# A change to a kernel

A Trainium2 kernel in raw Bass. Each change is traced through the code before it is run; then its result is given, and at the end why.

## The inputs

From the reference program:

~~~python
D_MODEL = 1024
BATCH = 1
SEQ = 1024
DEPTH = 1
DEC_BATCH = 8
DEC_SEQ = 4
PAST_LEN = 4096
PAGE_SIZE = 128
N_Q_HEADS = 8
N_KV_HEADS = 2
Q_PER_KV = N_Q_HEADS // N_KV_HEADS
HEAD_DIM = 64
ATTN_WIDTH = N_Q_HEADS * HEAD_DIM
KV_WIDTH = N_KV_HEADS * HEAD_DIM
CMP_BLOCK = 32
CMP_STRIDE = 16
CMP_RATIO = CMP_BLOCK // CMP_STRIDE
SLC_BLOCK = 64
N_SELECT = 16
WINDOW = 512
WIN_Q_BLOCK = 128
SLC_Q_BLOCK = 64
SSM_WIDTH = D_MODEL // 2
SSM_GROUP = 16
N_SSM_GROUPS = SSM_WIDTH // SSM_GROUP
SSM_STATE = 64
DT_MIN = 1e-3
DT_MAX = 1e-1
N_BUCKETS = 32
MAX_DISTANCE = 128
D_FF = 4 * D_MODEL
IN_SPLITS = (ATTN_WIDTH,) + (KV_WIDTH,) * 6 + (3 * N_Q_HEADS, SSM_WIDTH, D_MODEL, D_MODEL)
IN_WIDTH = sum(IN_SPLITS)
RMS_EPS = 1e-6
NEG_INF = -1e30
TINY = 1e-30
kernel_name = 'nsa_s5_parallel_hybrid_step'
~~~

The reference program's inputs, by name, type and shape:

~~~text
x_prompt: float32 [1, 1024, 1024]
x_sample: float32 [8, 4, 1024]
cache_k_cmp: float32 [1, 320, 128, 2, 64]
cache_v_cmp: float32 [1, 320, 128, 2, 64]
cache_k_slc: float32 [1, 320, 128, 2, 64]
cache_v_slc: float32 [1, 320, 128, 2, 64]
cache_k_win: float32 [1, 8, 512, 2, 64]
cache_v_win: float32 [1, 8, 512, 2, 64]
state_ssm_re: float32 [1, 8, 32, 64]
state_ssm_im: float32 [1, 8, 32, 64]
page_table: int32 [8, 32]
c_prompt: float32 [1, 1024]
c_sample: float32 [8, 1024]
rel_bias: float32 [32, 8]
w_ada: float32 [1, 1024, 6144]
b_ada: float32 [1, 6144]
g_norm_mix: float32 [1, 1024]
g_norm_mlp: float32 [1, 1024]
w_in: float32 [1, 1024, 3864]
cmp_pe: float32 [1, 2, 32, 64]
cmp_w1: float32 [1, 2, 32, 64, 64]
cmp_b1: float32 [1, 2, 64]
cmp_w2: float32 [1, 2, 64, 64]
ssm_lambda_re: float32 [1, 32, 64]
ssm_lambda_im: float32 [1, 32, 64]
ssm_log_dt: float32 [1, 32]
ssm_b_re: float32 [1, 32, 64, 16]
ssm_b_im: float32 [1, 32, 64, 16]
ssm_c_re: float32 [1, 32, 16, 64]
ssm_c_im: float32 [1, 32, 16, 64]
ssm_d: float32 [1, 512]
w_glu: float32 [1, 512, 512]
w_br_attn: float32 [1, 512, 1024]
w_br_ssm: float32 [1, 512, 1024]
w_out: float32 [1, 1024, 1024]
w_ff1: float32 [1, 1024, 4096]
w_ff2: float32 [1, 4096, 1024]
g_final: float32 [1024]
~~~

## The kernel

This version passes the check below. Parts that the changes do not touch are left out, as marked.

~~~python
from contextlib import ExitStack
import numpy as np
import concourse.bass as bass
from concourse import mybir
ALU = mybir.AluOpType
ACT = mybir.ActivationFunctionType
F32 = mybir.dt.float32
F32R = mybir.dt.float32r
I32 = mybir.dt.int32
U32 = mybir.dt.uint32
AXX = mybir.AxisListType.X
P = 128
D = 1024
KD = D // P
T = 1024
TB = T // P
NSEQ, TS = 8, 4
NS = NSEQ * TS
NT = T + NS
SL = NT // 3
HQ, G, R, HD = 8, 2, 4, 64
KVW = G * HD
# ... lines 23 to 25 left out
CHK = 16
# ... lines 27 to 29 left out
SG, SI, SP = 32, 16, 64
# ... lines 31 to 46 left out
def load_wait(eng, sem, n):
    eng.wait_ge(sem, 16 * n)
# ... lines 49 to 53 left out
    def sem(name):
        taken.append(nc.alloc_semaphore(name=f"{name}_{stage}"))
        return taken[-1]
# ... lines 57 to 63 left out
        mm = pe.matmul(out[g:g + 32, :], scT[:, k, :], w[:, k, :], start=(k < 4), stop=(k >= 4), skip_group_check=True)
# ... lines 65 to 67 left out
def stage_inputs(nc, e):
    NBLK = ADA_EARLY // 4
    with ExitStack() as c:
        sb = lambda n, s, d=F32: c.enter_context(nc.sbuf_tensor(n, s, d))
        sem = stage_semaphores(nc, c, "in")
# ... lines 73 to 84 left out
        x_loaded = [sem(f"x_loaded{i}") for i in range(TB + 1)]
# ... lines 86 to 89 left out
        sums_set, squared, root, rstd_set, rows_act, rows_dve, h_turned, amp_set, modulated, samples = (sem(n) for n in (
# ... lines 91 to 251 left out
def stage_ssm(nc, e):
# ... lines 253 to 255 left out
    with ExitStack() as c:
        sb = lambda n, s, d=F32: c.enter_context(nc.sbuf_tensor(n, s, d))
        sem = stage_semaphores(nc, c, "ssm")
# ... lines 259 to 278 left out
        M = sb("M", [P, H8, E1])
# ... lines 280 to 400 left out
        def _(pe):
# ... lines 402 to 515 left out
            for b in range(4):
                if b >= 2:
                    pe.wait_ge(S["y_gelu_done"], 2 * b - 2)
                for q in range(0, 8, 2):
                    j = 4 * b + q // 2
                    outs = [bank[4 + 2 * (b % 2) + h][:, q // 2 * P:(q // 2 + 1) * P] for h in range(2)]
# ... lines 522 to 530 left out
            for b in range(4):
                outs = [[bank[h][32 * i:32 * i + NSEQ, b * 64:(b + 1) * 64] for i in range(4)] for h in range(2)]
# ... lines 533 to 828 left out
def table_steps(nc, e, sb, sem):
# ... lines 830 to 847 left out
        for kv in range(2):
            sp.dma_start(perow[:, kv, :], e.cmp_pe[0, kv].rearrange("(a s) d -> a (s d)", s=2)).then_inc(cmp_rows_loaded, 16)
            sp.dma_start(b1row[:, kv, :], e.cmp_b1[:, kv, :]).then_inc(cmp_rows_loaded, 16)
        for kv in range(2):
# ... lines 852 to 891 left out
        for kv in range(2):
# ... lines 893 to 899 left out
        for kv in range(2):
# ... lines 901 to 918 left out
        for kv in range(2):
            dve.tensor_copy(e.cbias[:, kv:kv + 1], bank[6][0:HD, kv:kv + 1]).then_inc(cmp_bias_kept, 1)
    def rows(dve):
# ... lines 922 to 936 left out
def stage_project(nc, e):
    NK, NX = len(ROWS_OF), len(ROWS_OF) + R
    with ExitStack() as c:
        sb = lambda n, s, d=F32: c.enter_context(nc.sbuf_tensor(n, s, d))
        sem = stage_semaphores(nc, c, "proj")
# ... lines 942 to 946 left out
        rows = sb("rows", [P, 2, TB + 1, KVW])
# ... lines 948 to 951 left out
        w_hi, w_split, products, kept, turned, rows_kept, values_laid, ones_set = (sem(n) for n in (
# ... lines 953 to 1053 left out
        def _(act):
# ... lines 1055 to 1057 left out
            for x in range(NX):
                for s in range(3):
# ... lines 1060 to 1070 left out
                    ins.then_inc(kept, 1)
# ... lines 1072 to 1076 left out
        def _(dve):
            def weights_lo(x):
                dve.wait_ge(w_hi, x - 1)
                dve.tensor_tensor(wlo[:, x % 2], arena[:, x % 2], whi[:, x % 2], ALU.subtract).then_inc(w_split, 1)
# ... lines 1081 to 1101 left out
def stage_compress(nc, e):
    NPG = 2 * NSEQ
    NI = NPG + 2
    PR = 4
    NCK = [PAST // CHK] * PR + [T // CHK] * 2 + [PAST // CHK] * (NPG - PR)
    NH = [2] * PR + [1] * 2 + [2] * (NPG - PR)
# ... lines 1108 to 1110 left out
    with ExitStack() as c:
        sb = lambda n, s, d=F32: c.enter_context(nc.sbuf_tensor(n, s, d))
        sem = stage_semaphores(nc, c, "cmp")
# ... lines 1114 to 1121 left out
        w1hi = sb("w1_hi", [P, 2, 8, 2, HD], F32R)
        w1lo = nc.alloc_sbuf_tensor_at("w1_lo", [P, 2, 8, 2, HD], F32R, offset=e.at_w1)
# ... lines 1124 to 1131 left out
        rows = [x.rearrange("a b (c s) g d -> (a b c) (s g d)", s=CHK) for x in (e.cache_k_cmp, e.cache_v_cmp)]
# ... lines 1133 to 1136 left out
        def _(sp):
            for i, src in ((PR, e.p_k_cmp), (PR + 1, e.p_v_cmp)):
                sp.wait_ge(regrouped, done_by(i - 2))
                sp.dma_start(raw[i % 2][0:T // CHK, 0, :], src[0, 0].rearrange("(c s) g d -> c (s g d)", s=CHK)).then_inc(prompt_rows_landed[i % 2], 16)
# ... lines 1141 to 1145 left out
        def _(pool):
            def gather(i):
                n, kv = page(i) // 2, i % 2
                if i >= 3:
                    pool.wait_ge(regrouped, done_by(i - 2))
                for half in range(2):
                    col = 2 * n + half
                    pool.indirect_dma_start(raw[i % 2][:, half, :], None, rows[kv],
                                            bass.IndirectOffsetOnAxis(ap=e.rowidx[:, col:col + 1], axis=0)).then_inc(pages_landed[i % 2], 16)
# ... lines 1155 to 1170 left out
        def _(pe):
            def second(i):
                kv, C = i % 2, NCK[i]
                pe.wait_ge(hidden_done, i + 1)
                if i >= 2:
                    pe.wait_ge(outputs_kept, i - 1)
# ... lines 1177 to 1187 left out
            def turn(i, b):
                m = min(NCK[i], P)
                y, half, sp2 = first[i] + b, b % NH[i], b // NH[i]
                if b == 0 and i == 0:
                    pe.wait_ge(e.first_regrouped, 2)
                elif b == 0:
# ... lines 1194 to 1203 left out
            for b in range(4 * NH[0]):
                turn(0, b)
            pe.wait_ge(hidden_cleared, 1)
            for i in range(NI):
                C, kv = NCK[i], i % 2
                if i < 2:
                    pe.wait_ge(w1_split, i + 1)
# ... lines 1211 to 1213 left out
                for sp in range(8):
                    if sp % 2 == 0:
                        pe.wait_ge(lo_kept, first[i] + (sp // 2 + 1) * NH[i])
                    hi, lo = (w[:, kv, sp, :, :].rearrange("p j e -> p (j e)") for w in (w1hi, w1lo))
# ... lines 1218 to 1223 left out
                    if i + 1 < NI and NH[i + 1] == 1 and sp % 2 == 1:
                        turn(i + 1, sp // 2)
                    if i + 1 < NI and NH[i + 1] == 2 and sp % 2 == 1:
# ... lines 1227 to 1231 left out
        def move(i, b, dst):
            m, half, sp2 = min(NCK[i], P), b % NH[i], b // NH[i]
# ... lines 1234 to 1237 left out
        def _(act):
            def keep_hi(i, b):
                act.wait_ge(turned, first[i] + b + 1)
                if i >= 1 and b % NH[i] == 0:
                    act.wait_ge(pairs_done, 4 * (i - 1) + b // NH[i] + 1)
                src, to = move(i, b, xhi)
                act.activation(to, src, ACT.Copy).then_inc(hi_kept, 1)
            def keep_low(i):
                C = NCK[i]
                act.wait_ge(pairs_done, 4 * (i + 1))
                if i >= 1:
                    act.wait_ge(sums_done, i)
                act.activation(low[:, 0:G * C], bank[4 + i % 2][HD:P, 0:G * C], ACT.Copy).then_inc(low_kept, 1)
            def hidden(i):
# ... lines 1252 to 1261 stand in the diff
                if i >= 2:
                    keep_low(i - 2)
                n = 4 * NH[i] if i < NI else 0
                for b in range(n):
                    keep_hi(i, b)
# ... lines 1267 to 1274 left out
        def _(dve):
            def keep_lo(i, b):
                dve.wait_ge(hi_kept, first[i] + b + 1)
                src, to = move(i, b, xlo)
                dve.tensor_tensor(to, src, move(i, b, xhi)[1], ALU.subtract).then_inc(lo_kept, 1)
            def sums(i):
                C = NCK[i]
# ... lines 1282 to 1286 left out
            def keep(i):
                n, kv, C = page(i) // 2, i % 2, NCK[i]
# ... lines 1289 to 1292 left out
                elif i == PR + 1:
                    for g in range(G):
                        ins = dve.tensor_copy(e.vcp[:, 2 * g * HD:(2 * g + 1) * HD], o[0:C, g * HD:(g + 1) * HD])
                elif kv == 0:
                    ins = dve.tensor_copy(e.kcT[:, n, :], o[:, 0:C])
                else:
# ... lines 1299 to 1315 stand in the diff
                n = 4 * NH[i] if i < NI else 0
                if i >= 3:
                    keep(i - 3)
                for b in range(n):
                    if b == 0 and i >= 2:
                        sums(i - 2)
                    keep_lo(i, b)
# ... lines 1323 to 1339 left out
def stage_prompt(nc, e):
# ... lines 1341 to 1384 left out
    with ExitStack() as c:
        sb = lambda n, s, d=F32: c.enter_context(nc.sbuf_tensor(n, s, d))
        sem = stage_semaphores(nc, c, "prompt")
# ... lines 1388 to 1399 left out
        (gates_turned, gates_kept, scores_done, dve_chain, maxima_done, exps_done, reciprocals_done, scaled, cmp_scaled, turned, turned_kept,
         values_done, outputs_kept) = (sem(n) for n in (
# ... lines 1402 to 1458 left out
        def _(pe):
# ... lines 1460 to 1507 left out
            def values(chunk):
# ... lines 1509 to 1512 left out
                if br == CMP:
# ... lines 1514 to 1519 left out
                    mm.then_inc(values_done, 1)
# ... lines 1521 to 1528 left out
                if t1 == n:
                    mm.then_inc(values_done, 1)
# ... lines 1531 to 1550 left out
        def _(pool):
# ... lines 1552 to 1561 left out
            def queries_lo(o):
# ... lines 1563 to 1565 left out
                for g in range(G):
                    if g or o:
                        pool.wait_ge(q_lo, 2 * o + g)
                    pool.tensor_tensor(qlo[lanes[g], i], e.qT[lanes[g], :, q], qst[lanes[g], i, :, g, :], ALU.subtract).then_inc(q_lo, 1)
                pool.wait_ge(q_lo, 2 * (o + 1))
            def scale(u):
# ... lines 1572 to 1575 left out
                pool.tensor_scalar(p, p, rinv[:, k:k + 1], gT[:, qb, h:h + 1], ALU.mult, ALU.mult).then_inc(scaled, 1)
# ... lines 1577 to 1580 left out
            for u in range(NU):
# ... lines 1582 to 1584 left out
                if x in (4, 6) and o + 1 < TB:
                    pool.wait_ge(scaled, scaled_after(u))
                    (queries_hi, queries_lo)[x // 2 - 2](o + 1)
        @block.scalar
        def _(act):
            def copies(u):
                n = U[u][5] // HQ if is_cmp(u) else P
                for y in range(-(-tiles[u] // 4)):
# ... lines 1593 to 1596 left out
                    if is_cmp(u):
                        if u and y == 0:
                            act.wait_ge(values_done, finished[u // PER - 1, None, CMP])
                        dst = ptc[0:n, t0:t1, :]
                    else:
                        k = u // PER * R + (u % PER - 1) // 4
                        if k >= 2 and (u % PER - 1) % 4 == 0 and y == 0:
                            act.wait_ge(values_done, finished[(k - 2) // R, (k - 2) % R // 2, U[u][2]])
# ... lines 1605 to 1607 left out
            for s in range(NU + LAG + 5):
# ... lines 1609 to 1620 left out
                if v >= PER and v % PER == 4:
                    o = v // PER - 1
                    qb = QUERY_ORDER[o]
                    act.wait_ge(values_done, finished[o, R // 2 - 1, WND])
                    act.activation(e.oT[:, :, qb * P:(qb + 1) * P], outp(o).rearrange("p (r q) -> p r q", r=R), ACT.Copy).then_inc(outputs_kept, 1)
# ... lines 1626 to 1636 left out
        def _(dve):
# ... lines 1638 to 1648 left out
            def keys_lo(br, g):
                h = slice(g * HD, (g + 1) * HD)
                dve.tensor_tensor(klo[h, br, g, :], e.kT[h, br, 0:T], kst[h, br, g, :], ALU.subtract).then_inc(k_ready, 1)
            for g in range(G):
                keys_lo(0, g)
            def maxima(u):
                qb, r, br, g, lo, n = U[u]
                dve.wait_ge(scores_done, u + 1)
                if br == CMP:
                    w = n // HQ
                    c0 = max(0, 8 * qb - 9)
                    rows = cmp_score(u).rearrange("p g (r n) -> p g r n", r=R)
                    near = rows[:, :, :, c0:w]
                    link(dve.tensor_tensor(near, near, e.bc[:, :, c0 - (8 * qb - 9):16].rearrange("p (g r) c -> p g r c", g=G), ALU.add))
                    link(dve.tensor_reduce(cmax[:, :, :], rows, AXX, ALU.max))
                    dve.tensor_tensor(rows, rows, cmax[:, :, :].unsqueeze(3).to_broadcast([P, G, R, w]), ALU.subtract).then_inc(maxima_done, 1)
# ... lines 1665 to 1693 left out
            for s in range(NU + 1):
                if s < NU:
                    maxima(s)
                if s and is_cmp(s - 1):
# ... lines 1698 to 1705 stand in the diff
    W = PAST + NS
    BLK = 64
    NBK = PAST // BLK
    GRP = 9
    KG = GRP * M
    TCMP, TWIN, TSLC = 0, 2, 7
    QW = W // 4
    NTL = TSLC + 33
    with ExitStack() as c:
        sb = lambda n, s, d=F32: c.enter_context(nc.sbuf_tensor(n, s, d))
        sem = stage_semaphores(nc, c, "decode")
        ring_own = sb("ring", [P, NR - 1, CHK, KVW])
# ... lines 1718 to 1724 stand in the diff
        kt_flat = e.qT[:, :, :].rearrange("p r t -> p (r t)")[:, 0:8 * 512]
        kt = kt_flat.rearrange("p (s x) -> p s x", s=8)
        wt_front = kt_flat.rearrange("p (t x) -> p t x", x=P)
        wt = lambda t: wt_front[:, t, :] if t < NWK else wt_end[:, t - NWK, :]
        def window_slots(t, extra):
            flat = t[:, :, :].rearrange("p b x -> p (b x)")
            parts = [flat[:, 512 * i:512 * (i + 1)] for i in range(3)] + [extra]
# ... lines 1732 to 1749 stand in the diff
        first_halves = [sem(f"first_half_landed{i}") for i in range(M)]
        partial_maxima = sem("partial_maxima")
        mx = sb("mx", [P, NBAT, 4])
        parts_sum = sb("parts_sum", [P, NBAT, 4])
# ... lines 1754 to 1757 left out
        rows = [x.rearrange("a b (c s) g d -> (a b c) (s g d)", s=CHK) for x in (e.cache_k_slc, e.cache_v_slc)]
        fine_rows = e.cache_k_slc.rearrange("a b (c s) g d -> (a b c) (s g d)", s=CHK // 2)
        NG = -(-NTL // 4)
        NGA = NG // 2
        BY_ACT = (0, 2, 3)
        @block.sync
        def _(sp):
            def window(n, slots, landed, cache):
                sp.dma_start(slots[n % M], cache[0, n].rearrange("(p j) g d -> p j (g d)", j=4)).then_inc(landed[n % M], 16)
            for n in range(M):
                window(n, kwin, window_keys_landed, e.cache_k_win)
            sp.wait_ge(keys_turned, 5 * M)
            for n in range(M, 2 * M):
# ... lines 1771 to 1779 stand in the diff
            for s in range(2):
                for m in range(M):
                    pool.indirect_dma_start(ring[m][:, s * CHK // 2:(s + 1) * CHK // 2, :].rearrange("p s x -> p (s x)"), None, fine_rows,
                                            bass.IndirectOffsetOnAxis(ap=e.rowfine[:, s * M + m:s * M + m + 1], axis=0))\
                        .then_inc((first_halves, ring_landed)[s][m], 16)
            for x in range(M, NBAT * 16):
# ... lines 1786 to 1796 stand in the diff
        def _(pe):
            def keys(b, y):
                for m in range(M):
                    z = KG * b + M * y + m
                    if y == 0:
                        load_wait(pe, window_keys_landed[m], b + 1)
                    elif b == 0 and y == 1:
                        load_wait(pe, first_halves[m], 1)
                    elif (y - 1) % 4 == 0 or (b == 0 and y == 3):
                        x = 8 * b + (y - 1) // 4 * 4 + m
                        load_wait(pe, ring_landed[x % NR], x // NR + 1)
# ... lines 1808 to 1812 left out
                    for j in range(4):
                        src = kwin[m][:, j, :] if y == 0 else ring[4 * ((y - 1) // 4) + m][:, 4 * ((y - 1) % 4) + j, :]
# ... lines 1815 to 1825 left out
            def turn(b, y):
                if y >= 4:
                    if y % 2:
                        pe.wait_ge(turned_kept_dve, NGA * b + (y - 4) // 2 + 1)
                    else:
                        pe.wait_ge(turned_kept_act, NGA * b + (y - 4) // 2 + 1)
                for t in range(4 * y, min(4 * y + 4, NTL)):
                    if t < TWIN:
                        pe.wait_ge(weights_scaled[b], 1)
                        src = Sc[b][:, t * P:(t + 1) * P]
                    elif t < TSLC:
                        pe.wait_ge(weights_scaled[b], 2)
                        a = (t - TWIN) * P
                        src = Sw[b][:, a:min(a + P, WIN + NS)]
                    else:
                        pe.wait_ge(weights_scaled[b], 3 if t < TSLC + CHK else 4)
                        a = (t - TSLC) * P
                        src = Ss[b][:, a:min(a + P, W)]
                    mm = pe.transpose(bank[y % 4][0:src.shape[1], (t % 4) * P:(t % 4 + 1) * P], src, e.ident)
                mm.then_inc(weights_turned, 1)
            for b in range(NBAT):
                if b:
                    pe.wait_ge(first_scores_kept, b)
                for m in range(M):
                    n = M * b + m
                    pe.matmul(bank[4][32 * m:32 * m + 32, 0:256], e.qbd[:, n, :], e.kcT[:, n, :], start=True, stop=True)
# ... lines 1852 to 1854 left out
                mm.then_inc(first_scores_done, 1)
# ... lines 1856 to 1863 left out
            for b in range(NBAT):
                for y in range(NG):
                    turn(b, y)
                if b:
                    pe.wait_ge(outputs_kept, b)
                pe.wait_ge(turned_kept_act, NGA * (b + 1))
                pe.wait_ge(turned_kept_dve, NGA * (b + 1))
                def add(m, v, t, k=P, first=False):
                    return pe.matmul(bank[6][32 * m:32 * m + 32, 0:P], wt(t)[0:k, 32 * m:32 * m + 32], v, start=first, stop=False,
                                     skip_group_check=True)
                for half in range(2):
                    for m in range(M):
                        add(m, e.vc[:, M * b + m, half, :], TCMP + half, first=half == 0)
# ... lines 1877 to 1886 stand in the diff
                    for s in range(CHK):
# ... lines 1888 to 1895 stand in the diff
                    mm = add(m, e.vnew[:, 0, :], TSLC + 32, NS)
                mm.then_inc(values_done, 1)
                pe.wait_ge(rows_kept, b + 1)
                pe.transpose(bank[6][:, 0:P], orow[:, :], e.ident).then_inc(rows_turned, 1)
        def copy_turned(copy, b, y):
            ins = None
            t0, t1 = 4 * y, min(4 * y + 4, NTL)
            for lo, hi, k in ((t0, min(t1, TWIN + 4), P), (TWIN + 4, TWIN + 5, NS), (max(t0, TWIN + 5), min(t1, TSLC + 32), P), (TSLC + 32, TSLC + 33, NS)):
# ... lines 1904 to 1908 left out
        def _(act):
# ... lines 1910 to 1912 left out
            def part(b, i):
                act.wait_ge(maxima_done[b], 3)
                s = Ss[b][:, i * QW:(i + 1) * QW]
                act.activation(s, s, ACT.Exp, bias=st[:, b, 2:3], accum_out=parts_sum[:, b, i:i + 1]).then_inc(exps_done[b], 1)
            def keep_turned(b):
                for y in range(0, NG, 2):
                    act.wait_ge(weights_turned, NG * b + y + 1)
                    copy_turned(lambda d, s: act.activation(d, s, ACT.Copy), b, y).then_inc(turned_kept_act, 1)
            for b in range(NBAT):
# ... lines 1922 to 1939 left out
            act.wait_ge(values_done, 1)
            keep_turned(1)
            act.wait_ge(weights_turned, NBAT * NG)
# ... lines 1943 to 1945 left out
        def _(dve):
# ... lines 1947 to 1962 left out
            def first_scores(b):
                dve.wait_ge(first_scores_done, b + 1)
# ... lines 1965 to 1980 left out
            def evac(b, y):
# ... lines 1982 to 1986 left out
                elif y == 1:
                    dve.tensor_copy(Ss[b][:, 0:512], src).then_inc(scores_kept, 1)
                else:
                    tt(by_block(Ss[b][:, (y - 1) * 512:y * 512]), by_block(src), block_mask(b, y), ALU.add).then_inc(scores_kept, 1)
# ... lines 1991 to 2027 left out
            def partial_max(b, i):
                dve.wait_ge(scores_kept, GRP * b + 2 * i + 3)
                dve.tensor_reduce(mx[:, b, i:i + 1], Ss[b][:, (0, 1024, 2048, 3072, W)[i]:(0, 1024, 2048, 3072, W)[i + 1]], AXX, ALU.max).then_inc(partial_maxima, 1)
# ... lines 2031 to 2042 left out
            def keep_turned(b):
                for y in range(1, NG, 2):
                    dve.wait_ge(weights_turned, NG * b + y + 1)
                    copy_turned(dve.tensor_copy, b, y).then_inc(turned_kept_dve, 1)
            def outputs(b):
                dve.wait_ge(values_done, b + 1)
# ... lines 2049 to 2055 left out
                ins.then_inc(outputs_kept, 1)
# ... lines 2057 to 2095 left out
def weight_slots(sb, sem, tag):
    return (sb("wraw" + tag, [P, NRAW, WK, P]), sb("whi" + tag, [P, NSPLIT, WK, P], F32R), sb("wlo" + tag, [P, NSPLIT, WK, P], F32R),
            [sem(f"w_loaded{i}") for i in range(NRAW)], sem("w_hi"), sem("w_split"))
def split_weights_hi(act, x, wraw, whi, w_loaded, w_hi, used):
# ... lines 2100 to 2102 left out
    act.activation(whi[:, x % NSPLIT], wraw[:, x % NRAW], ACT.Copy).then_inc(w_hi, 1)
def split_weights_lo(pool, x, wraw, whi, wlo, w_hi, w_split):
    pool.wait_ge(w_hi, x + 1)
    pool.tensor_tensor(wlo[:, x % NSPLIT], wraw[:, x % NRAW], whi[:, x % NSPLIT], ALU.subtract).then_inc(w_split, 1)
# ... lines 2107 to 2111 left out
        mm = pe.matmul(out, whi[:, kw, :], xhi(kx), start=False, stop=(i == n - 1))
# ... lines 2113 to 2116 left out
def stage_tail(nc, e):
# ... lines 2118 to 2126 left out
    M = T - TOK[2]
    rows = lambda tb: P if tb < TB else NS
    groups = ((0, 1), (2, 3, 4), (5, 6, 7, 8))
    with ExitStack() as c:
        sem = stage_semaphores(nc, c, "tail")
# ... lines 2132 to 2155 left out
        xT = place(at_hi, [P, KD, NT])
        mixT = place(at_mix, [P, KD, NT])
        nhi, nlo = (place(o, [P, KD, NT + NSH], F32R) for o in (at_lo, at_mix))
        yrow = place(at_mix, [P, TB + 1, D])
        grow = place(at_mix + (TB + 1) * D * 4, [P, D])
        junk = place(at_mix + (TB + 2) * D * 4, [P, 4, 512])
        ssum = place(at_mix + (TB + 4) * D * 4, [P, 3, TB + 1])
# ... lines 2163 to 2172 stand in the diff
        bank = e.bank
        win = e.w_in[0].rearrange("(k p) n -> p k n", p=P)
        w1 = e.w_ff1[0].rearrange("(k p) n -> p k n", p=P)
        w2 = e.w_ff2[0].rearrange("(k p) n -> p k n", p=P)
# ... lines 2177 to 2183 left out
        def split_done(x):
            return (w_split, x) if x else (e.first_split, 1)
        def used(x):
            if x < OUT0:
                return products, 12 * (x // 3) + (6, 9, 12)[x % 3]
            if x < MLP0:
                return outs, 3 * (x - OUT0) + 3
# ... lines 2191 to 2195 left out
        def _(sp):
            for x in range(1, NLOAD):
                if x >= 2:
                    sp.wait_ge(*split_done(x - 2))
                if x == LAST - 3:
                    sp.wait_ge(ups, NQ * NU1)
# ... lines 2202 to 2208 stand in the diff
                    a = f * P
                    if j:
                        sp.dma_start(dst[:, :, :], win[:, :, (GA0, GS0)[j - 1] + a:(GA0, GS0)[j - 1] + a + P]).then_inc(landed, 16)
# ... lines 2212 to 2216 left out
                elif x < MLP0:
# ... lines 2218 to 2228 left out
            for g in groups:
                for tb in g:
# ... lines 2231 to 2233 left out
                    sp.dma_start(out, yrow[0:rows(tb), tb, :]).then_inc(e.y_stored[tb % 3], 16)
# ... lines 2235 to 2237 left out
        def _(pe):
# ... lines 2239 to 2241 left out
            def total(v):
                f, s = v // 3, v % 3
                pe.wait_ge(squared, v + 1)
                pe.matmul(bank[5 + s][:, 0:width(s)], e.ones, sqn[:, v % 2, 0:width(s)], start=(f == 0), stop=(f == KD - 1)).then_inc(summed, 1)
            def down(x, s):
# ... lines 2247 to 2253 left out
                elif u:
                    pe.wait_ge(root, u)
                gemm(bank[4 + u % 4][:, 0:width(s)], x, ahi, alo, tok(s), every).then_inc(downs, 1)
            def turn(i):
                tb, part = turns[i]
                n = rows(tb)
# ... lines 2260 to 2262 left out
                for k in range(k0, k1):
                    mm = pe.transpose(bank[i % 4][0:n, (k - k0) * P:(k - k0 + 1) * P], xT[:, k, tb * P:tb * P + n], e.ident)
                mm.then_inc(y_turned, 1)
            for x in range(OUT0):
                f, j = x // 3, x % 3
                pe.wait_ge(*split_done(x))
                for s in range(3):
                    if j == 0:
                        for i, (_, hi, lo) in enumerate(sources):
                            n = 12 * f + 2 * s + i
                            if f == 0:
                                pe.wait_ge(o_split, n + 1)
                            if n >= 8:
                                pe.wait_ge(kept, n - 7)
                            gemm(bank[n % 8][:, 0:width(s)], x, hi, lo, tok(s), [(4 * i + k, k) for k in range(4)]).then_inc(products, 1)
                    else:
                        n = 12 * f + 3 + 3 * j + s
                        if f == 0 and j == 1:
                            pe.wait_ge(h_split, s + 1)
                        if n >= 8:
                            pe.wait_ge(kept, n - 7)
                        gemm(bank[n % 8][:, 0:width(s)], x, hhi, hlo, tok(s), every).then_inc(products, 1)
            for f in range(KD):
                pe.wait_ge(*split_done(OUT0 + f))
                for s in range(3):
                    u = 3 * f + s
                    if f == 0:
                        pe.wait_ge(m_split, 4 + s)
                    pe.wait_ge(*((kept, NM - 7 + u) if u < 5 else (added_out, u - 4)))
                    gemm(bank[u % 5][:, 0:width(s)], OUT0 + f, ahi, alo, tok(s), every).then_inc(outs, 1)
                    if u == 2:
                        pe.wait_ge(kept, NM)
                    if u >= 2:
                        total(u - 2)
            for x in range(MLP0, LAST):
                q, l = divmod(x - MLP0, FH + KD)
                pe.wait_ge(*split_done(x))
                for s in range(3):
# ... lines 2301 to 2311 left out
                    pe.wait_ge(*((added_out, 21 + u) if u < 4 else (normed, u - 3)))
# ... lines 2313 to 2334 left out
        def _(act):
            def weights_hi(x):
# ... lines 2337 to 2339 left out
                act.activation(whi[x % 2][:, :, :], wraw[x % 2][:, :, :], ACT.Copy).then_inc(w_hi, 1)
            def parts_hi(s):
                for raw, hi, _ in sources:
                    act.activation(hi[:, :, tok(s)], raw[:, :, tok(s)], ACT.Copy).then_inc(o_hi, 1)
            def keep_branches(f, s):
                for i in range(2):
                    n = 12 * f + 2 * s + i
                    act.wait_ge(products, n + 1)
                    if f:
                        act.wait_ge(mixed, 3 * (f - 1) + s + 1)
                    act.activation(brs[:, i, s, 0:width(s)], bank[n % 8][:, 0:width(s)], ACT.Copy).then_inc(kept, 1)
            def gate(f, i, s):
                n = 12 * f + 6 + 3 * i + s
                g = 6 * f + 3 * i + s
                act.wait_ge(products, n + 1)
                if g >= 3:
                    act.wait_ge(scaled, g - 2)
                act.activation(sq[:, g % 3, 0:width(s)], bank[n % 8][:, 0:width(s)], ACT.Sigmoid).then_inc(kept, 1)
            def mix_hi(s, k0, k1):
                act.activation(ahi[:, k0:k1, tok(s)], mixT[:, k0:k1, tok(s)], ACT.Copy).then_inc(m_hi, 1)
            def norm_in(v):
                f, s = v // 3, v % 3
                act.wait_ge(added_out, v + 1)
                if v >= 2:
                    act.wait_ge(summed, v - 1)
                act.activation(sqn[:, v % 2, 0:width(s)], xT[:, f, tok(s)], ACT.Square).then_inc(squared, 1)
# ... lines 2366 to 2420 left out
            for s in range(3):
                load_wait(act, h_loaded[s], 1)
                act.activation(hhi[:, :, tok(s)], mixT[:, :, tok(s)], ACT.Copy).then_inc(h_hi, 1)
            for x in range(OUT0):
                f, j = x // 3, x % 3
                for s in range(3):
                    if j == 0:
                        keep_branches(f, s)
                    else:
                        gate(f, j - 1, s)
                        if f == KD - 1 and j == 1:
                            if s == 0:
                                act.wait_ge(mixed, 3 * KD - 3)
                                act.wait_ge(products, NM - 6)
                            mix_hi(s, 0, KD - 1)
                        if f == KD - 1 and j == 2:
                            for v in ((), (0,), (1, 2))[s]:
                                act.wait_ge(mixed, 3 * KD - 2 + v)
# ... lines 2439 to 2450 left out
            for s in range(3):
                act.wait_ge(summed, 3 * KD - 2 + s)
# ... lines 2453 to 2476 left out
        def _(pool):
            for x in range(1, NLOAD):
                pool.wait_ge(w_hi, x)
                pool.tensor_tensor(wlo[x % 2][:, :, :], wraw[x % 2][:, :, :], whi[x % 2][:, :, :], ALU.subtract).then_inc(w_split, 1)
        @block.vector
        def _(dve):
            def parts_lo(s):
                for i, (raw, hi, lo) in enumerate(sources):
                    dve.wait_ge(o_hi, 2 * s + i + 1)
                    dve.tensor_tensor(lo[:, :, tok(s)], raw[:, :, tok(s)], hi[:, :, tok(s)], ALU.subtract).then_inc(o_split, 1)
            def weigh(f, i, s):
# ... lines 2488 to 2490 left out
                dve.wait_ge(kept, 12 * f + 6 + 3 * i + s + 1)
                dve.tensor_tensor(b, b, sq[:, g % 3, 0:w], ALU.mult).then_inc(scaled, 1)
                if i:
                    dve.wait_ge(scaled, g + 1)
                    dve.tensor_tensor(mixT[:, f, tok(s)], brs[:, 0, s, 0:w], b, ALU.add).then_inc(mixed, 1)
            def mix_lo(s, k0, k1, n):
                dve.wait_ge(m_hi, n)
                dve.tensor_tensor(alo[:, k0:k1, tok(s)], mixT[:, k0:k1, tok(s)], ahi[:, k0:k1, tok(s)], ALU.subtract).then_inc(m_split, 1)
            chained = [0]
            def add(done, u, b, f, s, gate_at, added):
                a, m = TOK[s], min(width(s), T - TOK[s])
                gx = e.mod[:, gate_at * KD + f, :]
                dve.wait_ge(done, u + 1)
                if s == 2 and u > 2:
                    dve.wait_ge(added, u)
                ins = dve.scalar_tensor_tensor(out=xT[:, f, a:a + m], in0=b[:, 0:m], scalar=gx[:, 0:1], in1=xT[:, f, a:a + m],
                                               op0=ALU.mult, op1=ALU.add)
                if s == 2:
                    chained[0] += 1
                    dve.tensor_tensor(by_token(tmp[:, :]), by_token(b[:, m:m + NS]), wide(gx[:, 1:NC9]), ALU.mult).then_inc(chain, 1)
                    dve.wait_ge(chain, chained[0])
                    ins = dve.tensor_tensor(xT[:, f, T:NT], xT[:, f, T:NT], tmp[:, :], ALU.add)
                ins.then_inc(added, 1)
            def norm_lo(v):
                f, s = v // 3, v % 3
                a, m = TOK[s], min(width(s), T - TOK[s])
                if s == 2:
                    dve.wait_ge(added_out, v + 1)
                    chained_samples(f)
                dve.wait_ge(n_hi, v + 3)
                ins = dve.scalar_tensor_tensor(out=nlo[:, f, NSH + a:NSH + a + m], in0=xT[:, f, a:a + m], scalar=amp[:, f, 0:1],
                                               in1=nhi[:, f, NSH + a:NSH + a + m], op0=ALU.mult, op1=ALU.subtract)
                if s == 2:
                    ins = dve.tensor_tensor(nlo[:, f, NSH + T:NSH + NT], tmp[:, :], nhi[:, f, NSH + T:NSH + NT], ALU.subtract)
                ins.then_inc(n_split, 1)
            def chained_samples(f):
                dve.tensor_tensor(by_token(tmp[:, :]), by_token(xT[:, f, T:NT]), wide(amp[:, f, 1:NC9]), ALU.mult).then_inc(scaled_samples, 1)
# ... lines 2528 to 2548 left out
            def low(u):
# ... lines 2550 to 2552 left out
                dve.tensor_tensor(alo[:, l, tok(s)], sq[:, u % 3, 0:width(s)], ahi[:, l, tok(s)], ALU.subtract).then_inc(a_split, 1)
            def keep_rows(i):
                tb, part = turns[i]
                n, (k0, k1) = rows(tb), ROWS[part]
# ... lines 2557 to 2559 left out
            def finish(g):
# ... lines 2561 to 2570 left out
                for tb in groups[g]:
                    if tb % 2 == 0:
                        n = rows(tb)
# ... lines 2574 to 2576 left out
            dve.wait_ge(o_split, 6)
            for s in range(3):
                dve.wait_ge(h_hi, s + 1)
                dve.tensor_tensor(hlo[:, :, tok(s)], mixT[:, :, tok(s)], hhi[:, :, tok(s)], ALU.subtract).then_inc(h_split, 1)
            dve.wait_ge(h_split, 3)
# ... lines 2582 to 2587 left out
                        if f == KD - 1 and i == 1:
                            mix_lo(s, KD - 1, KD, s + 4)
            dve.tensor_scalar(amp[:, :, :], e.mod[:, 4 * KD:5 * KD, :], 1.0, None, ALU.add).then_inc(amp_set, 1)
# ... lines 2591 to 2600 stand in the diff
                    dve.tensor_tensor(nlo[:, :, 0:NC9], e.mod[:, 3 * KD:4 * KD, :], nhi[:, :, 0:NC9], ALU.subtract)
                    dve.tensor_tensor(nlo[:, :, NC9:NSH], e.mod[:, 3 * KD:4 * KD, NSEQ:NC9], nhi[:, :, NC9:NSH], ALU.subtract)
                if u % 3:
                    norm_lo(u - 1)
# ... lines 2605 to 2640 left out
            for s in range(3):
                for f in (6, 7):
# ... lines 2643 to 2647 left out
                    elif f == 6:
# ... lines 2649 to 2654 left out
def stages(nc, e):
    kept = ExitStack()
    e.ossmT = kept.enter_context(nc.sbuf_tensor("ossmT", [P, SSM // P, NT], F32, side="right"))
    with nc.sbuf_tensor("hT", [P, KD, NT], F32, side="right") as hT:
        e.hT = hT
        with nc.sbuf_tensor("wu", [P, KD, SSM], F32, side="right") as wu:
            e.wu = wu
            with nc.sbuf_tensor("xT", [P, KD, NT], F32, side="right") as xT:
                e.xT = xT
# ... lines 2664 to 2669 left out
            e.hhi = nc.alloc_sbuf_tensor_at("h_hi", [P, KD, NT], F32R, offset=AT_SPLIT)
            e.w_raw = nc.alloc_sbuf_tensor_at("w_raw", [P, 2, KD, P], F32, offset=AT_SPLIT + KD * NT * 4)
            e.w_lo = nc.alloc_sbuf_tensor_at("w_lo", [P, 2, KD, P], F32R, offset=AT_SPLIT + KD * NT * 4)
            e.w_hi = nc.alloc_sbuf_tensor_at("w_hi", [P, 2, KD, P], F32R, offset=AT_SPLIT + KD * NT * 4 + 2 * KD * P * 4)
# ... lines 2674 to 2680 left out
        e.vwin = sb("vwin", [P, TB, 3 * HD])
# ... lines 2682 to 2689 left out
        e.rowidx = sb("rowidx", [P, NSEQ * 2], U32)
# ... lines 2691 to 2694 left out
        e.kcT = sb("kcT", [P, NSEQ, 256])
# ... lines 2696 to 2701 left out
        e.w1T = sb2("w1T", [P, 2, 8, 2, HD])
# ... lines 2703 to 2717 left out
def build(nc, ins, outs):
# ... lines 2719 to 2729 left out
    with ExitStack() as c:
# ... lines 2731 to 2733 left out
        sem = lambda n: c.enter_context(nc.semaphore(n))
# ... lines 2735 to 2753 left out
        e.x_keep = nc.dram_tensor("x_keep", (P, KD, NT), F32, kind="Internal").ap()
# ... lines 2755 to 2797 left out
_OUTS = [(1, T, D), (NSEQ, TS, D)] + [(1, 1, T, G, HD)] * 4 + [(1, 1, WIN, G, HD)] * 2 + [(1, 1, SG, SP)] * 2 \
    + [(1, NSEQ, TS, G, HD)] * 4 + [(1, NSEQ, WIN, G, HD)] * 2 + [(1, NSEQ, SG, SP)] * 2
def kernel(**inputs):
# ... lines 2801 to 2810 left out
    outs = [nc.dram_tensor(f"out_{i}", s, F32, kind="ExternalOutput").ap() for i, s in enumerate(_OUTS)]
# ... lines 2812 to 2814 left out
~~~

## The check

Each version is built for the chip and then run in the instruction-level simulator with its race detector on. The run must end, and the outputs must be finite and agree with the reference within bounds. A version can fail by a data race, a semaphore race, a deadlock, NaN or inf, wrong values, a read of memory that it has not written, or a refusal by the build. The simulator fills memory that was never written with NaN and refuses most reads of bytes that still belong to an earlier tile.

## Change 1, to the kernel above

~~~diff
--- before.py
+++ after.py
@@ -1252,10 +1252,8 @@
                 C = NCK[i]
                 act.wait_ge(sums_done, i + 1)
                 act.activation(hid[:, :, 0:C - 1], hid[:, :, 0:C - 1], ACT.Silu, bias=e.cbias[:, i % 2:i % 2 + 1]).then_inc(hidden_done, 1)
-            for b in range(2):
-                keep_hi(0, b)
             act.activation(w1hi[:, 0], e.w1T[:, 0], ACT.Copy).then_inc(w1_hi_set, 1)
-            for b in range(2, 4 * NH[0]):
+            for b in range(4 * NH[0]):
                 keep_hi(0, b)
             act.activation(w1hi[:, 1], e.w1T[:, 1], ACT.Copy).then_inc(w1_hi_set, 1)
             for i in range(1, NI + 1):
@@ -1299,17 +1297,15 @@
                     ins = dve.tensor_copy(e.vc[:, n, :, :], o[:, 0:2 * P].rearrange("p (h f) -> p h f", h=2))
                 ins.then_inc(outputs_kept, 1)
             dve.memset(hid[:, :, :], 0.0).then_inc(hidden_cleared, 1)
+            dve.wait_ge(w1_hi_set, 1)
+            dve.tensor_tensor(w1lo[:, 0], e.w1T[:, 0], w1hi[:, 0], ALU.subtract).then_inc(w1_split, 1)
+            for b in range(4 * NH[0]):
+                keep_lo(0, b)
             for g in range(G):
                 for r in range(R):
                     a = (g * R + r) * TS
                     dve.tensor_copy(e.qbd[g * HD:(g + 1) * HD, :, a:a + TS],
                                     e.qT[g * HD:(g + 1) * HD, r, T:NT].rearrange("p (n t) -> p n t", t=TS))
-            for b in range(2):
-                keep_lo(0, b)
-            dve.wait_ge(w1_hi_set, 1)
-            dve.tensor_tensor(w1lo[:, 0], e.w1T[:, 0], w1hi[:, 0], ALU.subtract).then_inc(w1_split, 1)
-            for b in range(2, 4 * NH[0]):
-                keep_lo(0, b)
             dve.wait_ge(w1_hi_set, 2)
             dve.tensor_tensor(w1lo[:, 1], e.w1T[:, 1], w1hi[:, 1], ALU.subtract).then_inc(w1_split, 1)
             for i in range(1, NI + 1):
@@ -1698,8 +1694,8 @@
                     cmp_weights((s - 1) // PER)
                 if s and (s - 1) % PER and (s - 1) % PER % 2 == 0:
                     reciprocals(s - 1)
-                if s in (1, 2):
-                    keys_lo(1, s - 1)
+                if s in (2, 3):
+                    keys_lo(1, s - 2)
 def stage_decode(nc, e):
     NR = 8
     NBAT, M = 2, 4
@@ -1718,7 +1714,10 @@
         spare = e.bt[:, :, :].rearrange("p h x -> p (h x)").rearrange("p (s x) -> p s x", s=CHK)
         ring = [ring_own[:, i] for i in range(NR - 1)] + [spare]
         NWK = 32
+        LATE = 3 * NR
         Ss = [sb(f"Ss{b}", [P, W]) for b in range(NBAT)]
+        ring += [Ss[0][:, i * CHK * KVW:(i + 1) * CHK * KVW].rearrange("p (s x) -> p s x", s=CHK) for i in range(2)]
+        slot = lambda x: x % NR if x < LATE else NR + x - LATE if x < LATE + 2 else x - LATE - 2
         Sw = [sb("Sw", [P, WIN + NS]), e.kT[:, 1, 256:256 + WIN + NS]]
         Sc = [sb("Sc", [P, 256]), e.kT[:, 1, 0:256]]
         wt_end = sb("wt_end", [P, NTL - NWK, P])
@@ -1732,18 +1731,21 @@
             return [x.rearrange("p (j x) -> p j x", j=4) for x in parts]
         kwin = window_slots(e.vslc, e.kT[:, 0, 0:512])
         vwin = window_slots(e.vwin, e.kT[:, 0, 512:1024])
+        compressed = e.kcT[:, :, :].rearrange("p n x -> p (n x)")
+        late_vwin = [compressed[:, 512 * i:512 * (i + 1)].rearrange("p (j x) -> p j x", j=4) for i in range(M)]
         gd = e.gd
         sc = sb("sc", [P, NBK + 1])
         scs = [sb(f"scs{b}", [P, NBK + 1]) for b in range(NBAT)]
         m8 = sb("m8", [P, 8])
         st = sb("st", [P, NBAT, 8])
-        ring_landed = [sem(f"ring_landed{i}") for i in range(NR)]
+        ring_landed = [sem(f"ring_landed{i}") for i in range(NR + 2)]
         window_keys_landed = [sem(f"window_keys_landed{i}") for i in range(M)]
+        late_values_landed = [sem(f"late_values_landed{i}") for i in range(M)]
         window_values_landed = [sem(f"window_values_landed{i}") for i in range(M)]
         (first_scores_done, first_scores_kept, blocks_summed, keys_turned, keys_kept_act, keys_kept_dve, scores_done, scores_kept, weights_turned,
-         turned_kept_act, turned_kept_dve, values_read, window_values_read, values_done, outputs_kept) = (sem(n) for n in (
+         turned_kept_act, turned_kept_dve, values_read, values_done, outputs_kept) = (sem(n) for n in (
             "first_scores_done", "first_scores_kept", "blocks_summed", "keys_turned", "keys_kept_act", "keys_kept_dve", "scores_done", "scores_kept",
-            "weights_turned", "turned_kept_act", "turned_kept_dve", "values_read", "window_values_read", "values_done", "outputs_kept"))
+            "weights_turned", "turned_kept_act", "turned_kept_dve", "values_read", "values_done", "outputs_kept"))
         selection_step, maxima_done, exps_done, weights_scaled = ([sem(f"{n}{b}") for b in range(NBAT)] for n in (
             "selection_step", "maxima_done", "exps_done", "weights_scaled"))
         rows_kept, rows_turned = sem("rows_kept"), sem("rows_turned")
@@ -1771,9 +1773,9 @@
                 window(n, kwin, window_keys_landed, e.cache_k_win)
             for n in range(M):
                 window(n, vwin, window_values_landed, e.cache_v_win)
+            sp.wait_ge(first_scores_done, NBAT)
             for n in range(M, 2 * M):
-                sp.wait_ge(window_values_read, n - M + 1)
-                window(n, vwin, window_values_landed, e.cache_v_win)
+                window(n, late_vwin, late_values_landed, e.cache_v_win)
         @block.gpsimd
         def _(pool):
             load_wait(pool, window_keys_landed[0], 1)
@@ -1786,11 +1788,13 @@
                 kv, b, half, m = x // 16, x // 8 % 2, x // 4 % 2, x % 4
                 if 8 <= x < 24:
                     pool.wait_ge(keys_turned, KG * ((x - 8) // 8) + M * (4 * half + 4) + m + 1)
-                elif x >= 24:
-                    pool.wait_ge(values_read, 4 * half + m + 1)
+                elif x >= LATE + 2:
+                    pool.wait_ge(values_read, x - LATE - 1)
+                elif x >= LATE:
+                    pool.wait_ge(weights_turned, NG)
                 col = 2 * (M * b + m) + half
-                pool.indirect_dma_start(ring[x % NR].rearrange("p s x -> p (s x)"), None, rows[kv],
-                                        bass.IndirectOffsetOnAxis(ap=e.rowidx[:, col:col + 1], axis=0)).then_inc(ring_landed[x % NR], 16)
+                pool.indirect_dma_start(ring[slot(x)].rearrange("p s x -> p (s x)"), None, rows[kv],
+                                        bass.IndirectOffsetOnAxis(ap=e.rowidx[:, col:col + 1], axis=0)).then_inc(ring_landed[slot(x)], 16)
             pool.wait_ge(e.first_hi_done, 1)
             pool.tensor_tensor(e.first_lo[:, :, :], e.first_raw[:, :, :], e.first_hi[:, :, :], ALU.subtract).then_inc(e.first_split, 1)
         @block.tensor
@@ -1877,10 +1881,8 @@
                 for j in range(4):
                     for m in range(M):
                         if j == 0:
-                            load_wait(pe, window_values_landed[m], b + 1)
-                        mm = add(m, vwin[m][:, j, :], TWIN + j)
-                        if j == 3:
-                            mm.then_inc(window_values_read, 1)
+                            load_wait(pe, (window_values_landed, late_values_landed)[b][m], 1)
+                        add(m, (vwin, late_vwin)[b][m][:, j, :], TWIN + j)
                 for m in range(M):
                     add(m, e.vnew[:, 1, :], TWIN + 4, NS)
                 for half in range(2):
@@ -1888,8 +1890,8 @@
                         for m in range(M):
                             x = 16 + 8 * b + 4 * half + m
                             if s == 0:
-                                load_wait(pe, ring_landed[x % NR], x // NR + 1)
-                            mm = add(m, ring[x % NR][:, s, :], TSLC + CHK * half + s)
+                                load_wait(pe, ring_landed[slot(x)], 1 if slot(x) >= NR else x // NR + 1)
+                            mm = add(m, ring[slot(x)][:, s, :], TSLC + CHK * half + s)
                             if s == CHK - 1:
                                 mm.then_inc(values_read, 1)
                 for m in range(M):
@@ -2163,10 +2165,11 @@
         stot = place(at_mix + (TB + 4) * D * 4 + 128, [P, 2, TB + 1])
         w_loaded = [sem(f"w_loaded{i}") for i in range(2)]
         h_loaded = [sem(f"h_loaded{i}") for i in range(3)]
-        (w_hi, w_split, o_hi, o_split, h_hi, h_split, products, kept, scaled, mixed, m_hi, m_split, x_loaded, outs, added_out, squared, summed,
+        x_loaded = [sem(f"x_loaded{i}") for i in range(4)]
+        (w_hi, w_split, o_hi, o_split, h_hi, h_split, products, kept, scaled, mixed, m_hi, m_split, outs, added_out, squared, summed,
          amp_set, n_hi, n_split, scaled_samples, root, rstd_set, ups, biases, normed, relus, squares, a_hi, a_split, downs, added_down,
          chain, gain_loaded, sums_cleared, y_turned, y_squared, y_kept, totals, y_root, y_rstd, y_done_dve, y_done_act) = (sem(n) for n in (
-            "w_hi w_split o_hi o_split h_hi h_split products kept scaled mixed m_hi m_split x_loaded outs added_out squared summed "
+            "w_hi w_split o_hi o_split h_hi h_split products kept scaled mixed m_hi m_split outs added_out squared summed "
             "amp_set n_hi n_split scaled_samples root rstd_set ups biases normed relus squares a_hi a_split downs added_down "
             "chain gain_loaded sums_cleared y_turned y_squared y_kept totals y_root y_rstd y_done_dve y_done_act").split())
         block = c.enter_context(nc.Block())
@@ -2202,7 +2205,9 @@
                     sp.dma_start(grow[:, :], e.g_final_row.unsqueeze(0).to_broadcast([P, D])).then_inc(gain_loaded, 16)
                 if x == OUT0 + 2:
                     sp.wait_ge(products, NM)
-                    sp.dma_start(xT[:, :, :], e.x_keep).then_inc(x_loaded, 16)
+                    for k in range(3):
+                        sp.dma_start(xT[:, k, :], e.x_keep[:, k, :]).then_inc(x_loaded[k], 16)
+                    sp.dma_start(xT[:, 3:KD, :], e.x_keep[:, 3:KD, :]).then_inc(x_loaded[3], 16)
                 dst, landed = wraw[x % 2], w_loaded[x % 2]
                 if x < OUT0:
                     f, j = x // 3, x % 3
@@ -2591,10 +2596,11 @@
             dve.wait_ge(amp_set, 1)
             dve.tensor_tensor(amp[:, :, :], amp[:, :, :], e.vec[:, KD:2 * KD].unsqueeze(2).to_broadcast([P, KD, NC9]), ALU.mult).then_inc(amp_set, 1)
             dve.wait_ge(amp_set, 2)
-            load_wait(dve, x_loaded, 1)
             for u in range(3 * KD):
                 if u % 3 == 0 and u:
                     norm_lo(u - 1)
+                if u % 3 == 0 and u // 3 < 4:
+                    load_wait(dve, x_loaded[u // 3], 1)
                 add(outs, u, bank[u % 5], u // 3, u % 3, 2, added_out)
                 if u == 0:
                     dve.wait_ge(n_hi, 2)
~~~

### Trace

**Step 1. The diff, hunk by hunk.**
- `stage_compress`, Act: `w1hi[:, 0]` moves ahead of every `keep_hi(0, b)`.
- `stage_compress`, DVE: `w1lo[:, 0]` moves ahead of every `keep_lo(0, b)`, and the `e.qbd` copies move behind them.
- `stage_prompt`, DVE: `keys_lo(1, g)` moves from s = 1, 2 to s = 2, 3.
- `stage_decode`, storage: two slots over `Ss[0]`, a map `slot(x)`, `late_vwin` over `e.kcT`, two more `ring_landed`, four `late_values_landed`; `window_values_read` goes.
- `stage_decode`, SP, Pool and PE: new waits and new slot indices.
- `stage_tail`: `x_loaded` becomes four semaphores, the load of `xT` becomes four DMAs, and the DVE wait moves into the loop over u.

**Step 2. Compress: can the new order deadlock?** Act's printed order is now `w1hi[:, 0]` (w1_hi_set 1), `keep_hi(0, 0..7)`, `w1hi[:, 1]` (2). The first needs nothing from DVE. DVE clears `hid`, waits for 1, writes `w1lo[:, 0]` (w1_split 1), then runs `keep_lo(0, 0..7)`, each behind `hi_kept`. PE turns item 0 and consumes `w1_split` only later, at `pe.wait_ge(w1_split, i + 1)`. DVE's wait for 2 follows its eight `keep_lo`, which free whatever PE and Act need for their eight pieces. There is no cycle.

**Step 3. Compress: which ordering went away?** Formerly `keep_lo(0, 0)` stood before `w1lo[:, 0]`, and its chain was `hi_kept`, `turned`, `e.first_regrouped >= 2`. Now `w1hi[:, 0]` and `w1lo[:, 0]` no longer stand behind that chain. `w1hi` comes from `sb` and is a separate allocation. `w1lo` sits at `e.at_w1`, and the line that sets that address is left out. `e.w1T` is filled in a previous stage, and its writer is also left out. The `w1T` read never had a printed semaphore of its own. No printed line shows an overlap, so this stays a residual risk. The counts are unchanged: w1_hi_set 1, 2 and w1_split 1, 2. `e.qbd` is read in decode, at `e.qbd[:, n, :]`, so its later write still precedes its printed reader; `e.qT` is only read here.

**Step 4. Prompt: does a score need a key half before DVE produces it?** DVE runs `maxima(s)` before `keys_lo`, and `maxima(s)` waits for `scores_done` s + 1. If unit 2 used branch 1, DVE would wait in `maxima(2)` for its own later work. The unit order is left out, but the reuse line shows its structure: `k = u // PER * R + (u % PER - 1) // 4` with `finished[(k - 2) // R, (k - 2) % R // 2, U[u][2]]`. Four groups of four units share one block. The pair index is k % 4 // 2, and group k - 2 has the same branch as group k. So each group holds one branch, two r and two g; units 1 to 4 share a branch and 5 to 8 take the other. Branch 0's lows are made before the loop. `keys_lo(1, 0)` now follows `maxima(2)` and `keys_lo(1, 1)` follows `maxima(3)`, both before `maxima(5)`. The total of `k_ready` increments is the same. The PE wait itself is left out; the structure indicates it is met.

**Step 5. Ring slots.** The map gives x = 0..23 -> x % 8, x = 24, 25 -> 8, 9, and x = 26..31 -> 0..5. Each slot is 16 * 128 = 2048 elements. Two take 4096 of `W` = 4128, in bounds.
- x = 26 waits for values_read 1. PE increments for x = 16, 17, ... in order, so 1 means x = 16 (slot 0) has been read.
- x = 31 waits for 6, which is x = 21 in slot 5. Correct.
- Landing counts for slot 0: x = 0, 8, 16, 26, four DMAs. PE waits for 26 // 8 + 1 = 4. Slot 5 has 5, 13, 21, 31 and PE waits for 31 // 8 + 1 = 4. Slots 8 and 9 land once and are awaited with 1.
- Key reads use `ring[4 * ((y - 1) // 4) + m]`, at most index 7.

Two DMAs on one semaphore are not in flight together, since each reuse waits for the previous contents to be read.

**Step 6. Is `Ss[0]` dead when x = 24 is issued?** `pool.wait_ge(weights_turned, NG)` has NG = 10. `turn(0, y)` increments once for y = 0..9, and y = 9 transposes the last tile of `Ss[0]`. The Trainium skill's TensorE page says MATMULs complete in program order, so 10 covers all transpose reads. The exponentials precede through `weights_scaled[0]`, on which the turns wait. Batch 1's printed work uses `Ss[1]`. Afterwards only PE reads these slots, behind `ring_landed[8]` and `[9]`.

**Step 7. Pool's stall at x = 24.** Batch 0's values need x = 16..23, all issued earlier and gated by `keys_turned` only; x = 23 needs 36 + 36 = 72, which both batches' keys reach before the first turn. `turn(0, 9)` depends on Act and DVE evacuation, not on Pool's later DMAs. `values_read` 1..6 needs only x = 16..23. No cycle appears.

**Step 8. Late window values.** `compressed` holds 8 * 256 = 2048 columns, four slots of 512, viewed as [128, 4, 128]. SP waits for `first_scores_done` 2, incremented after the last matmul of each batch's first scores, the printed readers of `e.kcT`. SP has already issued the window keys n = 4..7 that PE's batch 1 needs, and vwin n = 0..3. n = 4..7 goes to slot and semaphore n % 4 = 0..3. PE at b = 1 waits for `late_values_landed[m]` 1 and reads `late_vwin[m]`; b = 0 uses `vwin`. With no reuse of `vwin`, dropping `window_values_read` removes no needed guard. `mm` is still bound by the later `add` before its increments.

**Step 9. Legality.** DMA destinations are SBUF with partitions in dim 0 and contiguous free runs. The fp32 moving operand from `Ss[0]` or `e.kcT` has the same [128, 128] shape as before. No SBUF is added. The net is five semaphores in decode and three in the tail.

**Step 10. Tail.** Rows 0, 1, 2 go to `x_loaded[0..2]` and rows 3..7 to `x_loaded[3]`. DVE waits at u = 0, 3, 6, 9. `add` at u touches row u // 3; u = 9 covers rows 3..7. `norm_lo(u - 1)` before the wait reads the previous row, already loaded. Act's `norm_in(v)` follows `added_out` v + 1, so the row has landed. All four DMAs stay behind `products` NM, so whatever `xT` overlays is released as before. Each semaphore gets one DMA and one threshold.

**Step 11. Weighing.** No fault follows from a printed line. The riskiest new access is the DMA into `Ss[0]`, closed by `pool.wait_ge(weights_turned, NG)`. What remains are the bytes at `e.at_w1` and the hidden unit order. The forecast is that the version passes.

Verdict before the run: it passes the check (chance of passing: 84 in 100).

### Result

The version passed the check.

## Why change 1 passed

A near version failed with a semaphore race:

~~~text
SemaphoreRace: PE (I-11307) waits for semaphore $126 window_values_landed0_decode >= 16, which can be met by SP (I-10537) (incremented it to 16) and also by SP (I-10542) (incremented it to 32): on hardware the wait may pass after either.
~~~

From that version to this one:

~~~diff
--- before.py
+++ after.py
@@ -1741,4 +1741,5 @@
         ring_landed = [sem(f"ring_landed{i}") for i in range(NR + 2)]
         window_keys_landed = [sem(f"window_keys_landed{i}") for i in range(M)]
+        late_values_landed = [sem(f"late_values_landed{i}") for i in range(M)]
         window_values_landed = [sem(f"window_values_landed{i}") for i in range(M)]
         (first_scores_done, first_scores_kept, blocks_summed, keys_turned, keys_kept_act, keys_kept_dve, scores_done, scores_kept, weights_turned,
@@ -1775,5 +1776,5 @@
             sp.wait_ge(first_scores_done, NBAT)
             for n in range(M, 2 * M):
-                window(n, late_vwin, window_values_landed, e.cache_v_win)
+                window(n, late_vwin, late_values_landed, e.cache_v_win)
         @block.gpsimd
         def _(pool):
@@ -1881,5 +1882,5 @@
                     for m in range(M):
                         if j == 0:
-                            load_wait(pe, window_values_landed[m], b + 1)
+                            load_wait(pe, (window_values_landed, late_values_landed)[b][m], 1)
                         add(m, (vwin, late_vwin)[b][m][:, j, :], TWIN + j)
                 for m in range(M):
~~~

The easiest place to break was the second batch of window values. SP no longer waits for `window_values_read`. It waits for `sp.wait_ge(first_scores_done, NBAT)`, which PE satisfies in its earlier loop, before the value phase. That wait frees `e.kcT`, the memory under `late_vwin`, but does not show that PE has passed its batch 0 wait for window values.

Separate destinations therefore did not suffice. In the near version both loads for a slot incremented `window_values_landed[n % M]`. PE's batch 0 wait for 16 could be met by SP (I-10537), which brought the semaphore to 16, or by SP (I-10542), which brought it to 32. The message shows the race: the later load's increment is ordered neither after the wait nor after the increment that the wait counts.

Here the late loads use `window(n, late_vwin, late_values_landed, e.cache_v_win)`, and PE waits with `load_wait(pe, (window_values_landed, late_values_landed)[b][m], 1)`. Each of the eight semaphores gets one DMA and one threshold of 16. The Trainium skill's DMA page gives the chip-side reason: the engines of a DMA finish independently, so increments from two DMAs in flight on one semaphore can mix, and a wait can pass before the first has fully landed. The near version on a chip is not run.

The trace in hindsight. The forecast was right. Step 8 decided it: it traced the late loads to their own storage and to `late_values_landed[m]`, with threshold 1. It justified dropping `window_values_read` by "no reuse of `vwin`", which covers the data but not the semaphore. It did not ask whether batch 0's wait could be met by a late load, the hazard that the near run shows.

Step 3 rested on left-out lines for `e.at_w1` and the writer of `e.w1T`. Step 4 inferred the unit order and did not see the PE wait. The pass settles both doubts for the simulator's check, and nothing about the chip.

To carry over. When a double-buffered load gets a fresh destination and loses its wait for the reader, check the completion semaphore too: if a wait counts only the earlier load, and nothing orders the later DMA after that wait or after the earlier one's completion, the two must not share a semaphore.
